# A change to a kernel

A Trainium2 kernel in raw Bass. Each change is traced through the code before it is run; then its result is given, and at the end why.

## The inputs

From the reference program:

~~~python
D_MODEL = 1024
BATCH = 1
SEQ = 2048
DEPTH = 1
CHUNK = 64
Q_BLOCK = 128
N_MEM = 256
EPS = 1e-6
ROPE_THETA = 500000.0
SB_HEADS = 8
SB_HEAD_DIM = D_MODEL // 16
SB_WIDTH = SB_HEADS * SB_HEAD_DIM
DF_HEADS = 4
DF_QK_DIM = D_MODEL // 32
DF_V_DIM = 2 * DF_QK_DIM
DF_WIDTH = DF_HEADS * DF_V_DIM
DF_ROT_DIMS = DF_QK_DIM // 4
MEM_HEADS = 4
MEM_HEAD_DIM = D_MODEL // 16
MEM_WIDTH = MEM_HEADS * MEM_HEAD_DIM
MIX_WIDTH = SB_WIDTH + DF_WIDTH + MEM_WIDTH
PROJ_SIZES = (SB_WIDTH, SB_WIDTH, SB_WIDTH, SB_WIDTH,
              2 * DF_HEADS * DF_QK_DIM, 2 * DF_HEADS * DF_QK_DIM,
              DF_WIDTH, DF_WIDTH,
              MEM_WIDTH, MEM_WIDTH)
PROJ_WIDTH = sum(PROJ_SIZES)
kernel_name = 'hymba_stickbreak_diffattn_memxattn_block'
_drawn_inputs = setup_inputs
def setup_inputs(seed: int = 0) -> dict:
    key = jax.random.key(seed)
    ks = jax.random.split(key, 12)
    f32 = jnp.float32
    x = jax.random.normal(ks[0], (BATCH, SEQ, D_MODEL), f32)
    mem = jax.random.normal(ks[1], (BATCH, N_MEM, D_MODEL), f32)
    offset = jax.random.randint(ks[2], (BATCH, 1), 0, 4096, dtype=jnp.int32)
    positions = (offset + jnp.arange(SEQ, dtype=jnp.int32)[None, :]).astype(jnp.int32)
    w_in = jax.random.normal(ks[3], (DEPTH, D_MODEL, PROJ_WIDTH), f32) * D_MODEL ** -0.5
    w_mem_kv = jax.random.normal(ks[4], (DEPTH, D_MODEL, 2 * MEM_WIDTH), f32) * D_MODEL ** -0.5
    w_out = jax.random.normal(ks[5], (DEPTH, MIX_WIDTH, D_MODEL), f32) * MIX_WIDTH ** -0.5
    g_pre = 1.0 + 0.02 * jax.random.normal(ks[6], (DEPTH, D_MODEL), f32)
    g_post = 1.0 + 0.02 * jax.random.normal(ks[7], (DEPTH, D_MODEL), f32)
    g_mem = 1.0 + 0.02 * jax.random.normal(ks[8], (DEPTH, D_MODEL), f32)
    g_subln = 1.0 + 0.02 * jax.random.normal(ks[9], (DEPTH, DF_V_DIM), f32)
    df_lambda = 0.1 * jax.random.normal(ks[10], (DEPTH, 4, DF_QK_DIM), f32)
    return {'x': x, 'mem': mem, 'positions': positions, 'w_in': w_in, 'w_mem_kv': w_mem_kv,
            'w_out': w_out, 'g_pre': g_pre, 'g_post': g_post, 'g_mem': g_mem,
            'g_subln': g_subln, 'df_lambda': df_lambda}
def setup_inputs(seed=0):
    import zlib
    import numpy as np
    out = dict(_drawn_inputs(seed))
    spreads = {}
    factors = {'g_post': 4.056, 'g_mem': 8.0, 'g_subln': 5.688, 'df_lambda': 4.744}
    for name, (base, spread) in spreads.items():
        noise = np.random.default_rng([zlib.crc32(name.encode()), seed]).standard_normal(out[name].shape)
        drawn = base * np.exp(spread * noise) if base else spread * noise
        out[name] = __import__('jax').numpy.asarray(drawn.astype(out[name].dtype))
    for name, factor in factors.items():
        out[name] = (out[name] * factor).astype(out[name].dtype)
    return out
~~~

## The kernel

This version passes the check below. Parts that the changes do not touch are left out, as marked.

~~~python
from contextlib import ExitStack
import math
import numpy as np
import concourse.bass as bass
from concourse import mybir
F32 = mybir.dt.float32
F32R = mybir.dt.float32r
BF16 = mybir.dt.bfloat16
I32 = mybir.dt.int32
ACT = mybir.ActivationFunctionType
ALU = mybir.AluOpType
AXX = mybir.AxisListType.X
P = 128
D = 1024
S = 2048
DC = D // P
SB = S // P
TQ = 512
NT = S // TQ
NMEM = 256
EPS = 1e-6
HD = 64
SB_H, DF_H, M_H = 8, 4, 4
DQ = 32
V_W = (SB_H + DF_H) * HD
WIDE, NARROW = 256, 128
N_V, N_G = V_W // WIDE, D // WIDE
C_SB = N_V + N_G
C_MK = C_SB + SB_H
C_M = C_MK + 4
C_DF = C_M + M_H // 2
NEG = -1e30
Z_MAX = 44.0
THETA = 500000.0
LAMBDA_INIT = 0.8 - 0.6 * math.exp(-0.3 * 0)
SB_STEPS = [(t, kb, max(0, kb - 4 * t)) for t in range(NT) for kb in range(4 * t + 4)]
N_ST = len(SB_STEPS)
SB_LAST = {t: max(i for i, s in enumerate(SB_STEPS) if s[0] == t) for t in range(NT)}
Z_BANK = (0, 1, 2, 3, 6)
PJ_BANK = (7, 6, 7, 7)
SB_PROJECT = ((1, 3), (2, 5), (3, 14))
SB_SPLIT = SB_PROJECT[-1][1] + 4
SB_MULS = [i for i, s in enumerate(SB_STEPS) if s[1] > 0]
DF_STEPS = [(t, kb, max(0, kb - 4 * t), m) for t in range(NT) for kb in range(4 * t + 4) for m in range(2)]
N_DF = len(DF_STEPS)
DF_UNITS = []
# ... lines 47 to 50 left out
N_UN = len(DF_UNITS)
def df_unit_range(t):
    idx = [u for u, x in enumerate(DF_UNITS) if x[1] == t]
    return idx[0], idx[-1] + 1
def df_order(final):
    out = [("u", u) for u in range(*df_unit_range(0))]
    step = 0
# ... lines 58 to 76 left out
DF_ORDER = {final: df_order(final) for final in (False, True)}
def build(nc, x, mem, positions, w_wide, w_narrow, w_out, g_pre, g_post, g_mem, g_subln,
          df_lambda, const_sq, const_col, out):
    ctx = ExitStack()
    with ctx:
        def sb(name, shape, dt, stack=ctx):
            return stack.enter_context(nc.sbuf_tensor(name, shape, dt))
        def sem(name):
            return ctx.enter_context(nc.semaphore(name))
        def dram(name, shape):
            return nc.dram_tensor(name, shape, F32, kind="Internal").ap()
# ... lines 88 to 104 left out
        ring = sb("ring", [P, 6, TQ], F32)
        v1 = sb("v1", [P, SB, HD + 1], F32)
        acc = sb("acc", [P, 2, 4, HD], F32)
        ps = ctx.enter_context(nc.psum_tensor("ps", [P, 8, 512], F32))
# ... lines 109 to 122 left out
                sb_s = sb("sb_s", [P, S], F32R, a)
                sb_ma = sb("sb_ma", [P, S], F32R, a)
                sb_mb = sb("sb_mb", [P, S], F32R, a)
                sp_hi = sb("sp_hi", [P, 2, TQ], F32R, a)
                sp_lo = sb("sp_lo", [P, 2, TQ], F32R, a)
# ... lines 128 to 154 left out
        def w_hi(cols, dc):
            return w_hl[:, dc * cols:(dc + 1) * cols]
        def w_lo(cols, dc):
            return w_hl[:, (DC + dc) * cols:(DC + dc + 1) * cols]
        def raw(cols, dc):
            return w_raw[:, dc * cols:(dc + 1) * cols]
# ... lines 161 to 164 left out
        def col(k, u, n=1):
            return small[:, 8 + 8 * k + 4 * u:8 + 8 * k + 4 * u + n]
# ... lines 167 to 173 left out
        pos_in, trig_ch, trig_val, trig_out = sem("pos_in"), sem("trig_ch"), sem("trig_val"), sem("trig_out")
        sp_ps, sp_act, sp_dve = sem("sp_ps"), sem("sp_act"), sem("sp_dve")
        sb_z, sb_e, sb_ln, sb_sp, sb_hi, sb_lo, sb_cum, sb_w, sb_o, sb_acc, sb_ch = (
            sem("sb_" + n) for n in ("z", "e", "ln", "sp", "hi", "lo", "cum", "w", "o", "acc", "ch"))
        sb_zero = sem("sb_zero")
        sb_v, sb_yout = sem("sb_v"), [sem("sb_yout0"), sem("sb_yout1")]
        mm_in, mm_sq, mm_ch, mm_ln, mm_y0, mm_h, mm_ps, mm_hi, mm_lo, mm_kv, mm_ka, mm_kd = (
            sem("mm_" + n) for n in ("in", "sq", "ch", "ln", "y0", "h", "ps", "hi", "lo", "kv", "ka", "kd"))
        m_pj, m_qhi, m_qlo = sem("m_pj"), sem("m_qhi"), sem("m_qlo")
# ... lines 183 to 201 left out
        v_rows = v_scr.rearrange("h (b p) d -> h p b d", p=P)
        w_raw_n = w_raw[:, 0:DC * NARROW]
        @block.sync
        def _(sp):
# ... lines 206 to 212 left out
            def load_x(t, u):
                sp.dma_start(xb[:, u, :], x[bass.ts(t, P), :]).then_inc(x_in[u], 16)
# ... lines 215 to 241 left out
            with sp.Fori(0, N_G - 1) as c:
                sp.wait_ge(w_lo_ok, c * DC + (N_V + 1) * DC)
                sp.dma_start(w_raw[:], w_wide[c + (N_V + 1)]).then_inc(w_raw_in, 16)
                store_gates(c)
            sp.wait_ge(w_lo_ok, C_SB * DC)
            sp.dma_start(w_raw_n, w_narrow[0]).then_inc(w_raw_in, 16)
            sp.wait_ge(trig_val, 2)
            sp.dma_start(rot_scr[0], turns[:]).then_inc(trig_out, 16)
            sp.dma_start(rot_scr[1], trig[:]).then_inc(trig_out, 16)
            store_gates(N_G - 1)
            for q in range(2):
                sp.wait_ge(vg_out[q], 1 + 32 * 4 * (N_V + N_G))
            sp.wait_ge(trig_out, 32)
            with sp.Fori(0, SB_H) as h:
                sp.wait_ge(sb_o, 1 + h * N_ST)
                sp.dma_start(v1[:, :, 0:HD], v_rows[h]).then_inc(sb_v, 16)
                sp.wait_ge(w_lo_ok, h * DC + (C_SB + 1) * DC)
                sp.dma_start(w_raw_n, w_narrow[h + 1]).then_inc(w_raw_in, 16)
                for t in range(NT):
                    sp.wait_ge(sb_acc, 1 + h * N_ST + (SB_LAST[t] + 1))
                    sp.dma_start(y_rows[t][:, :, bass.ts(h, HD)], acc[:, t % 2]).then_inc(sb_yout[t % 2], 16)
            sp.wait_ge(sb_acc, 1 + SB_H * N_ST)
            sp.dma_start(mem_g, g_mem.broadcast_to((P, D))).then_inc(mm_in, 16)
            sp.dma_start(mem_x, mem[0:P, :]).then_inc(mm_in, 16)
            sp.wait_ge(mm_h, 1)
            sp.dma_start(mem_x, mem[P:2 * P, :]).then_inc(mm_in, 16)
            for c in range(C_MK, C_M):
                sp.wait_ge(w_lo_ok, (c + 1) * DC)
                sp.dma_start(w_raw_n, w_narrow[c + 1 - C_SB]).then_inc(w_raw_in, 16)
            for p in range(2):
                sp.wait_ge(w_lo_ok, (C_M + p + 1) * DC)
                sp.dma_start(w_raw_n, w_narrow[C_M + p + 1 - C_SB]).then_inc(w_raw_in, 16)
                for qb in range(SB):
                    sp.wait_ge(m_y, p * SB + qb + 1)
                    c0 = (SB_H + DF_H + 2 * p) * HD
                    sp.dma_start(y_scr[qb * P:(qb + 1) * P, c0:c0 + 2 * HD].rearrange("p (a d) -> p a d", a=2),
                                 acc[:, qb % 2, 0:2, :]).then_inc(m_yout[qb % 2], 16)
            def differential(h, final):
                for n in range(NT):
                    sp.wait_ge(df_t1, 1 + h * NT + n)
                    sp.wait_ge(df_t2, 1 + h * NT + n)
                    sp.dma_start(w_raw[:, DC * NARROW:].rearrange("p (q s) -> p q s", q=2)[:, 0, :],
                                 rot_scr[0, :, n * TQ:(n + 1) * TQ]).then_inc(df_cs, 16)
                    sp.dma_start(w_raw[:, DC * NARROW:].rearrange("p (q s) -> p q s", q=2)[:, 1, :],
                                 rot_scr[1, :, n * TQ:(n + 1) * TQ]).then_inc(df_cs, 16)
                    if n == 0:
                        sp.wait_ge(df_o, 1 + h * N_DF)
                        sp.dma_start(v1[:, :, 0:HD], v_rows[h + SB_H]).then_inc(df_v, 16)
                if not final:
                    sp.wait_ge(w_lo_ok, h * DC + (C_DF + 1) * DC)
                    sp.dma_start(w_raw_n, w_narrow[h + (C_DF + 1 - C_SB)]).then_inc(w_raw_in, 16)
                for t in range(NT):
                    sp.wait_ge(df_yok, h * NT + (t + 1))
                    sp.dma_start(y_rows[t][:, :, bass.ds(h * HD + SB_H * HD, HD)], acc[:, t % 2]).then_inc(df_yout[t % 2], 16)
# ... lines 296 to 302 left out
            def load_y(t, u):
                sp.dma_start(yb[:, u, :], y_scr[bass.ts(t, P), :]).then_inc(o_in[u], 16)
                sp.dma_start(gb[:, u, :], gate_scr[bass.ts(t, P), :]).then_inc(o_in[u], 16)
            def load_xr(t, u):
                sp.dma_start(xr[:, u, :], x[bass.ts(t, P), :]).then_inc(o_xr[u], 16)
            def store(t, u):
                sp.wait_ge(o_fin, t + 1)
                sp.dma_start(out[bass.ts(t, P), :], ob[:, u, :]).then_inc(o_out[u], 16)
# ... lines 311 to 325 left out
        def _(pe):
# ... lines 327 to 353 left out
                            if b == 7 and r == 1 and dc < DC - 1:
                                mm.then_inc(w_free, 1)
                    mm.then_inc(vg_ps, 1)
            def project(c, n, bank, done):
                for dc in range(DC):
                    if n == 0:
                        pe.wait_ge(w_lo_ok, c * DC + (dc + 1))
                    cols = slice(n * TQ, (n + 1) * TQ)
                    pe.matmul(ps[:, bank, :], w_hi(NARROW, dc), ht_hi[:, dc, cols], start=(dc == 0), stop=False)
                    pe.matmul(ps[:, bank, :], w_hi(NARROW, dc), ht_lo[:, dc, cols], start=False, stop=False)
                    mm = pe.matmul(ps[:, bank, :], w_lo(NARROW, dc), ht_hi[:, dc, cols], start=False, stop=(dc == DC - 1))
                    if n == NT - 1 and dc < DC - 1:
                        mm.then_inc(w_free, 1)
                mm.then_inc(done, 1)
            def sb_scores(h, i):
                t, kb, j0 = SB_STEPS[i]
                if kb == 0:
                    pe.wait_ge(sp_act, h * 12 + 3 * (t + 1))
                    pe.wait_ge(sp_dve, h * 8 + 2 * (t + 1))
                if i >= 5:
                    pe.wait_ge(sb_w, h * N_ST + (i - 4))
                z = ps[:, Z_BANK[i % 5], j0 * P:TQ]
                cols = slice(t * TQ + j0 * P, (t + 1) * TQ)
                diag = kb >= 4 * t
                pe.matmul(z, sb_s[:, kb * P:(kb + 1) * P], sb_ma[:, cols], start=True, stop=False)
                mm = pe.matmul(z, sb_s[:, kb * P:(kb + 1) * P], sb_mb[:, cols], start=False, stop=True)
                if diag:
                    mm = pe.matmul(ps[:, Z_BANK[i % 5], j0 * P:(j0 + 1) * P], ident_b[:], sb_mask[:], start=False, stop=True,
                                   skip_group_check=True)
                mm.then_inc(sb_z, 1)
            def sb_sums(h, i):
                j0 = SB_STEPS[i][2]
                pe.wait_ge(sb_lo, h * N_ST + (i + 1))
                for part in (sp_hi, sp_lo):
                    mm = pe.matmul(ps[:, Z_BANK[i % 5], j0 * P:TQ], negtri[:], part[:, i % 2, j0 * P:TQ], start=False, stop=True,
                                   skip_group_check=True)
                mm.then_inc(sb_cum, 1)
            def sb_values(h, i):
                t, kb, j0 = SB_STEPS[i]
                if i == 0:
                    pe.wait_ge(sb_v, h * 16 + 16)
                pe.wait_ge(sb_acc, 1 + h * N_ST + max(0, i - 1))
                pe.wait_ge(sb_w, h * N_ST + (i + 1))
                for j in range(j0, 4):
                    mm = pe.matmul(ps[:, 4 + i % 2, j * (HD + 1):(j + 1) * (HD + 1)], ring[:, 3 + i % 2, j * P:(j + 1) * P],
                                   v1[:, kb, :], start=True, stop=True)
                mm.then_inc(sb_o, 1)
            pe.wait_ge(vg_ok, 8 * (N_V + N_G + 1))
            def stick(h, final):
                for i in range(N_ST + 4):
                    for n, at in SB_PROJECT:
                        if i == at:
                            if n >= 2:
                                pe.wait_ge(sp_act, h * 12 + 3 * (1 if n == 2 else 3))
                                pe.wait_ge(sp_dve, h * 8 + 2 * (1 if n == 2 else 3))
                            project(h + C_SB, n, PJ_BANK[n], sp_ps)
                    if i == N_ST and not final:
                        project(h + (C_SB + 1), 0, PJ_BANK[0], sp_ps)
                    if i < N_ST:
                        sb_scores(h, i)
                    if 3 <= i < N_ST + 3:
                        sb_sums(h, i - 3)
                    if i >= 4:
                        sb_values(h, i - 4)
            project(C_SB, 0, PJ_BANK[0], sp_ps)
            pe.wait_ge(sb_zero, 1)
            with pe.Fori(0, SB_H - 1) as h:
                stick(h, False)
            stick(SB_H - 1, True)
            for b in range(2):
                pe.wait_ge(mm_h, b + 1)
                for dc in range(DC):
# ... lines 426 to 534 left out
            def differential(h, final):
                for n in range(NT + 1):
                    if n < NT:
                        if n < 2:
                            pe.wait_ge(df_mx, 1 + h * N_UN)
                        else:
                            pe.wait_ge(df_x, h * NT + (n - 1))
                        project(h + C_DF, n, 2 + n % 2, df_pj)
                    if n >= 1:
                        k = n - 1
                        if k >= 2:
                            pe.wait_ge(df_t2, 1 + h * NT + (k - 1))
                        pe.wait_ge(df_x, h * NT + (k + 1))
                        pe.matmul(ps[:, k % 2, :], rotperm[:], ring[:, k % 2, :], start=True, stop=True).then_inc(df_px, 1)
                pe.wait_ge(df_rows0, h * 2 + 2)
                for what, k in DF_ORDER[final]:
                    if what == "u":
                        df_unit(h, k)
                    if what == "s":
                        df_scores(h, k)
                    if what == "p":
                        df_values(h, k)
# ... lines 557 to 595 left out
        def _(act):
            act.preload_act_table_set("natural_log_exp_and_others")
            def split_hi(c, cols, dc, free, whole=False):
                if dc == 0:
                    act.wait_ge(w_raw_in, c * 16 + 16)
                if free is not None:
                    done, value = free
                    if dc < DC - 1 and not whole:
                        act.wait_ge(w_free, c * (DC - 1) + (dc + 1 - (DC - 1)))
                    else:
                        act.wait_ge(done, value)
                nc.scalar.activation(w_hi(cols, dc), raw(cols, dc), ACT.Copy).then_inc(w_hi_ok, 1)
            def rsqrt_of(var, ln, y0, var_ok, n, ln_ok, y0_ok):
                act.wait_ge(var_ok, n)
                nc.scalar.activation(ln, var, ACT.Ln).then_inc(ln_ok, 1)
                act.wait_ge(ln_ok, n)
                nc.scalar.activation(y0, ln, ACT.Exp, scale=-0.5).then_inc(y0_ok, 1)
            def norm_square(t, u):
                act.wait_ge(x_in[u], (t - u) * 8 + 16)
                act.wait_ge(ht_ps, 1 + t - 1) if not isinstance(t, int) or t >= 2 else None
                nc.scalar.activation(hb[:, u, :], xb[:, u, :], ACT.Square, accum_out=col(0, u)).then_inc(x_sq, 1)
            def norm_hi(t, u):
                act.wait_ge(ht_ps, 1 + t + 1)
                for g in range(2):
                    nc.scalar.activation(ht_hi[:, 4 * g:4 * g + 4, bass.ts(t, P)],
                                         ps[:, 2 * u + g, :].rearrange("p (c s) -> p c s", c=4), ACT.Copy).then_inc(ht_hi_ok, 1)
# ... lines 622 to 646 left out
            def vg_last(c):
                return (vg_ps, c * 8)
            with act.Fori(0, N_V) as c:
                for b in range(8):
# ... lines 651 to 654 left out
                    act.wait_ge(vg_ps, c * 8 + (b + 1))
                    nc.scalar.activation(ring[:, b % 2, :], ps[:, b, :], ACT.Copy).then_inc(vg_ok, 1)
            def gates(c, cols):
                for b in range(8):
                    if b == 7:
                        for dc in range(DC):
                            split_hi(c + (N_V + 1), cols, dc, (vg_ps, c * 8 + (N_V * 8 + 8)), whole=cols == NARROW)
                    act.wait_ge(vg_ok, c * 8 + (N_V * 8 + 8 + b - 1))
                    act.wait_ge(vg_ps, c * 8 + (N_V * 8 + b + 1))
                    nc.scalar.activation(ring[:, 2 + b % 2, :], ps[:, b, :], ACT.Exp, scale=-1.0).then_inc(vg_e, 1)
            with act.Fori(0, N_G - 1) as c:
                gates(c, WIDE)
            gates(N_G - 1, NARROW)
            def sb_exp_z(h, i):
                j0 = SB_STEPS[i][2]
                if i >= 3:
                    act.wait_ge(sb_lo, h * N_ST + (i - 2))
                act.wait_ge(sb_z, h * N_ST + (i + 1))
                nc.scalar.activation(ring[:, i % 3, j0 * P:], ps[:, Z_BANK[i % 5], j0 * P:], ACT.Exp).then_inc(sb_e, 1)
            def sb_log(h, i):
                j0 = SB_STEPS[i][2]
                act.wait_ge(sb_e, h * N_ST + (i + 1))
                nc.scalar.activation(ring[:, i % 3, j0 * P:], ring[:, i % 3, j0 * P:], ACT.Ln, bias=1.0).then_inc(sb_ln, 1)
            def sb_exp_w(h, i):
                j0 = SB_STEPS[i][2]
                if i >= 2:
                    act.wait_ge(sb_o, 1 + h * N_ST + (i - 1))
                act.wait_ge(sb_cum, h * N_ST + (i + 1))
                nc.scalar.activation(ring[:, 3 + i % 2, j0 * P:], ps[:, Z_BANK[i % 5], j0 * P:], ACT.Exp).then_inc(sb_w, 1)
            act.wait_ge(trig_out, 32)
            for q in range(2):
                act.wait_ge(vg_out[q], 1 + 32 * 4 * (N_V + N_G))
            def sb_stack_hi(h, n, k):
                cols, bank = slice(n * TQ, (n + 1) * TQ), PJ_BANK[n]
                act.wait_ge(sp_ps, h * NT + (n + 1))
                if k == 0:
                    nc.scalar.activation(sb_ma[0:HD, cols], ps[0:HD, bank, :], ACT.Copy, scale=HD ** -0.5).then_inc(sp_act, 1)
                if k == 1:
                    nc.scalar.activation(sb_s[HD:P, cols], ps[HD:P, bank, :], ACT.Copy).then_inc(sp_act, 1)
                if k == 2:
                    nc.scalar.activation(sb_ma[HD:P, cols], ps[0:HD, bank, :], ACT.Copy, scale=HD ** -0.5).then_inc(sp_act, 1)
            def stick(h, final):
                for i in range(N_ST + 3):
                    if i == SB_PROJECT[0][1]:
                        for k in range(3):
                            sb_stack_hi(h, 1, k)
                    if 1 <= i <= N_ST:
                        sb_log(h, i - 1)
                    if i < N_ST:
                        sb_exp_z(h, i)
                    if i >= 3:
                        sb_exp_w(h, i - 3)
                    for n, at in SB_PROJECT[1:]:
                        if at <= i < at + 3:
                            sb_stack_hi(h, n, i - at)
                    if i == N_ST and not final:
                        for k in range(3):
                            sb_stack_hi(h + 1, 0, k)
                    if SB_SPLIT <= i < SB_SPLIT + DC:
                        split_hi(h + (C_SB + 1), NARROW, i - SB_SPLIT, (sp_ps, h * NT + NT))
            for k in range(3):
                sb_stack_hi(0, 0, k)
            with act.Fori(0, SB_H - 1) as h:
                stick(h, False)
            stick(SB_H - 1, True)
            for b in range(2):
                act.wait_ge(mm_in, 32 + 16 * b)
                if b:
# ... lines 723 to 725 left out
                if b:
                    act.wait_ge(mm_ch, 6)
                    nc.scalar.activation(col(2, 1), col(1, 1), ACT.Ln).then_inc(mm_ln, 1)
                    act.wait_ge(mm_ln, 2)
                    nc.scalar.activation(col(3, 1), col(2, 1), ACT.Exp, scale=-0.5).then_inc(mm_y0, 1)
                act.wait_ge(mm_ps, b + 1)
                for g in range(2):
                    nc.scalar.activation(mt_hi[:, 4 * g:4 * g + 4, b * P:(b + 1) * P],
                                         ps[:, g, :].rearrange("p (c s) -> p c s", c=4), ACT.Copy).then_inc(mm_hi, 1)
            for k in range(4):
                for dc in range(DC):
                    split_hi(C_MK + k + 1, NARROW, dc, (mm_kv, k + 1))
                act.wait_ge(mm_kv, k + 1)
                if k < 2:
                    nc.scalar.activation(km_hi[:, k, :], ps[:, 2 + k, 0:NMEM], ACT.Copy).then_inc(mm_ka, 1)
                else:
                    nc.scalar.activation(vm[:, :, (k - 2) * P:(k - 1) * P], ps[:, 2 * k:2 * k + 2, 0:P], ACT.Copy).then_inc(mm_ka, 1)
            for p in range(2):
                for n in range(NT):
# ... lines 745 to 774 left out
            def df_exp(h, i):
                j0 = DF_STEPS[i][2]
                act.wait_ge(df_o, 1 + h * N_DF + max(0, i - 2))
                act.wait_ge(df_z, h * N_DF + (i + 1))
                nc.scalar.activation(ring[:, i % 3, j0 * P:], ps[:, i % 2, j0 * P:], ACT.Exp, scale=DQ ** -0.5).then_inc(df_e, 1)
            def differential(h, final):
                for n in range(NT + 1):
                    if n < NT:
                        if n >= 2:
                            act.wait_ge(df_t1, 1 + h * NT + (n - 1))
                            act.wait_ge(df_px, h * NT + (n - 1))
                        act.wait_ge(df_pj, h * NT + (n + 1))
                        nc.scalar.activation(ring[:, n % 2, :], ps[:, 2 + n % 2, :], ACT.Copy).then_inc(df_x, 1)
                    if n >= 1:
                        df_place_hi(h, n - 1)
                for what, k in DF_ORDER[final]:
                    if what == "s":
                        df_exp(h, k)
                        if not final and 8 <= k < 8 + DC:
                            split_hi(h + (C_DF + 1), NARROW, k - 8, (df_pj, h * NT + NT))
                    if what == "l":
                        rsqrt_of(col(4, 0, 4), col(5, 0, 4), col(6, 0, 4), df_var, h * NT + (k + 1), df_ln, df_y0)
                    if what == "w":
                        act.wait_ge(wo_in[k % 2], 16 * (k // 2 + 1))
                        nc.scalar.activation(wo_hi[:, k, :], w_raw[:, (k % 2) * D:(k % 2 + 1) * D], ACT.Copy).then_inc(wo_hi_ok, 1)
# ... lines 800 to 831 left out
        def _(dve):
            def split_lo(c, cols, dc):
                dve.wait_ge(w_hi_ok, c * DC + (dc + 1))
                nc.vector.tensor_tensor(w_lo(cols, dc), raw(cols, dc), w_hi(cols, dc).bitcast(F32), ALU.subtract).then_inc(w_lo_ok, 1)
# ... lines 836 to 855 left out
            def norm_var(t, u):
                dve.wait_ge(x_sq, t + 1)
                nc.vector.tensor_scalar(col(1, u), col(0, u), 1.0 / D, EPS, ALU.mult, ALU.add).then_inc(x_var, 1)
            def norm_rows(t, u):
                dve.wait_ge(x_y0, t + 1)
                newton(col(1, u), col(3, u), col(4, u), col(5, u), x_nr, t * 4)
                nc.vector.scalar_tensor_tensor(out=hb[:, u, :], in0=xb[:, u, :], scalar=col(5, u), in1=gpre_b[:],
                                               op0=ALU.mult, op1=ALU.mult).then_inc(h_rows, 1)
# ... lines 864 to 913 left out
            def gates(c, cols):
                for b in range(8):
                    if b == 7:
                        for dc in range(DC):
                            split_lo(c + (N_V + 1), cols, dc)
                    e = ring[:, 2 + b % 2, :]
                    dve.wait_ge(vg_e, c * 8 + (b + 1))
                    nc.vector.tensor_scalar(e, e, 1.0, None, ALU.add).then_inc(vg_ch, 1)
                    dve.wait_ge(vg_ch, c * 16 + (2 * b + 1))
                    nc.vector.reciprocal(e, e).then_inc(vg_ch, 1)
                    dve.wait_ge(vg_out[b % 2], 1 + c * 128 + (128 * N_V + 32 * (b // 2)))
                    dve.wait_ge(vg_ch, c * 16 + (2 * b + 2))
                    nc.vector.tensor_tensor(ring[:, b % 2, :], ps[:, b, :], e, ALU.mult).then_inc(vg_ok, 1)
            with dve.Fori(0, N_G - 1) as c:
                gates(c, WIDE)
            gates(N_G - 1, NARROW)
            def sb_softplus(h, i):
                j0 = SB_STEPS[i][2]
                dve.wait_ge(sb_ln, h * N_ST + (i + 1))
                sp_ = ring[:, i % 3, j0 * P:]
                nc.vector.scalar_tensor_tensor(out=sp_, in0=sp_, scalar=Z_MAX, in1=ps[:, Z_BANK[i % 5], j0 * P:],
                                               op0=ALU.min, op1=ALU.max).then_inc(sb_sp, 1)
                if i >= 2:
                    dve.wait_ge(sb_cum, h * N_ST + (i - 1))
                dve.wait_ge(sb_sp, h * N_ST + (i + 1))
                nc.vector.tensor_copy(sp_hi[:, i % 2, j0 * P:], sp_).then_inc(sb_hi, 1)
            def sb_add(h, i):
                t, kb, j0 = SB_STEPS[i]
                o = ps[:, 4 + i % 2, 0:4 * (HD + 1)].rearrange("p (j d) -> p j d", j=4)[:, j0:, :]
                a = acc[:, t % 2, j0:, :]
                dve.wait_ge(sb_o, 1 + h * N_ST + (i + 1))
                if kb == 0:
                    dve.wait_ge(sb_yout[t % 2], 1 + h * 32 + (16 if t >= 2 else 0))
                    nc.vector.tensor_copy(a, o[:, :, 0:HD]).then_inc(sb_acc, 1)
                    return
                dve.wait_ge(sb_acc, 1 + h * N_ST + i)
                nc.vector.scalar_tensor_tensor(out=a, in0=o[:, :, HD:HD + 1].broadcast_to((P, 4 - j0, HD)), scalar=-1.0, in1=a,
                                               op0=ALU.add, op1=ALU.mult).then_inc(sb_ch, 1)
                dve.wait_ge(sb_ch, h * len(SB_MULS) + (5 + SB_MULS.index(i)))
                nc.vector.tensor_tensor(a, o[:, :, 0:HD], a, ALU.subtract).then_inc(sb_acc, 1)
            def sb_stack_lo(h, n, k):
                cols, bank = slice(n * TQ, (n + 1) * TQ), PJ_BANK[n]
                dve.wait_ge(sp_act, h * 12 + (3 * n + 3))
                if k == 0:
                    nc.vector.scalar_tensor_tensor(out=sb_mb[HD:P, cols], in0=ps[0:HD, bank, :], scalar=HD ** -0.5,
                                                   in1=sb_ma[0:HD, cols].bitcast(F32), op0=ALU.mult, op1=ALU.subtract).then_inc(sp_dve, 1)
                if k == 1:
                    nc.vector.tensor_tensor(sb_s[0:HD, cols], ps[HD:P, bank, :], sb_s[HD:P, cols].bitcast(F32),
                                            ALU.subtract).then_inc(sp_dve, 1)
            def stick(h, final):
                for i in range(N_ST + 5):
                    if i == SB_PROJECT[0][1] + 1:
                        for k in range(2):
                            sb_stack_lo(h, 1, k)
                    if i >= 5:
                        sb_add(h, i - 5)
                    if 1 <= i <= N_ST:
                        sb_softplus(h, i - 1)
                    for n, at in SB_PROJECT[1:]:
                        if at + 3 <= i < at + 5:
                            sb_stack_lo(h, n, i - at - 3)
                    if i == N_ST and not final:
                        for k in range(2):
                            sb_stack_lo(h + 1, 0, k)
                    if SB_SPLIT < i <= SB_SPLIT + DC:
                        split_lo(h + (C_SB + 1), NARROW, i - SB_SPLIT - 1)
            nc.vector.memset(sb_mb[0:HD, :].bitcast(F32), 0.0).then_inc(sb_zero, 1)
            for k in range(2):
                sb_stack_lo(0, 0, k)
            with dve.Fori(0, SB_H - 1) as h:
                stick(h, False)
            stick(SB_H - 1, True)
            for b in range(2):
                dve.wait_ge(mm_sq, b + 1)
                nc.vector.tensor_scalar(col(1, b), col(0, b), 1.0 / D, EPS, ALU.mult, ALU.add).then_inc(mm_ch, 1)
# ... lines 989 to 1087 left out
            def differential(h, final):
                for n in range(NT + 1):
                    if n < NT:
                        dve.wait_ge(df_x, h * NT + (n + 1))
                        if n == 0:
                            dve.wait_ge(df_cs, h * 128 + 32)
                            nc.vector.tensor_tensor(ring[:, 2, :], ring[:, 0, :], cos_c, ALU.mult).then_inc(df_t1, 1)
                            for m in range(2):
                                nc.vector.memset(df_m[m][96:P, :].bitcast(F32), 0.0).then_inc(df_rows0, 1)
                    if n >= 1:
                        df_rotate(h, n - 1)
                        if n < NT:
                            dve.wait_ge(df_cs, h * 128 + 32 * (n + 1))
                            nc.vector.tensor_tensor(ring[:, 2 + n % 2, :], ring[:, n % 2, :], cos_c, ALU.mult).then_inc(df_t1, 1)
                dve.wait_ge(df_lo, h * NT + NT)
                for what, k in DF_ORDER[final]:
                    if what == "u":
                        df_unit(h, k)
                    if what == "s" and not final and 9 <= k < 9 + DC:
                        split_lo(h + (C_DF + 1), NARROW, k - 9)
                    if what == "f":
                        df_end(h, k)
                    if what == "g":
                        df_norm(h, k)
                    if what == "w":
                        dve.wait_ge(wo_hi_ok, k + 1)
                        nc.vector.tensor_tensor(wo_lo[:, k, :], w_raw[:, (k % 2) * D:(k % 2 + 1) * D], wo_hi[:, k, :].bitcast(F32),
                                                ALU.subtract).then_inc(wo_lo_ok, 1)
# ... lines 1116 to 1125 left out
            def out_gate(t, u, value):
                dve.wait_ge(o_in[u], value)
                nc.vector.tensor_tensor(yb[:, u, :], yb[:, u, :], gb[:, u, :], ALU.mult).then_inc(o_yg, 1)
            def out_lo(t, u):
                for g in range(2):
                    dve.wait_ge(o_thi, t * 2 + (g + 1))
                    nc.vector.tensor_tensor(yt_lo[:, u, 4 * g:4 * g + 4, :], ps[:, 2 * u + g, :].rearrange("p (c s) -> p c s", c=4),
                                            yt_hi[:, u, 4 * g:4 * g + 4, :].bitcast(F32), ALU.subtract).then_inc(o_tlo, 1)
# ... lines 1134 to 1166 left out
        def _(pool):
            with pool.Fori(0, SB_H) as h:
                for i in range(N_ST):
                    j0 = SB_STEPS[i][2]
                    pool.wait_ge(sb_hi, h * N_ST + (i + 1))
                    pool.sem_inc(pool_go, 1)
                    nc.gpsimd.tensor_tensor(sp_lo[:, i % 2, j0 * P:], ring[:, i % 3, j0 * P:],
                                            sp_hi[:, i % 2, j0 * P:].bitcast(F32), ALU.subtract).then_inc(sb_lo, 1)
            def differential(h):
                for n in range(NT):
                    cols = slice(n * TQ, (n + 1) * TQ)
                    pool.wait_ge(df_lo, h * NT + (n + 1))
                    for m in range(2):
                        for k, (dst, q0, src) in enumerate(((df_s, DQ, 2 * DQ + m * DQ), (df_m, 2 * DQ, m * DQ))):
                            pool.wait_ge(df_pl_p, 1 + h * 16 + (4 * n + 2 * m + k))
                            pool.sem_inc(pool_go, 1)
                            nc.gpsimd.tensor_scalar(dst[m][q0:q0 + DQ, cols], lo_tmp[src:src + DQ, n % 2, :].bitcast(F32),
                                                    1.0, 0.0, ALU.mult, ALU.add).then_inc(df_pl_p, 1)
            with pool.Fori(0, DF_H) as h:
                differential(h)
            pool.wait_ge(df_t2, 1 + DF_H * NT)
            pool.wait_ge(w_lo_ok, (C_DF + DF_H) * DC)
            for dc in range(DC):
                if dc >= 2:
                    pool.wait_ge(wo_lo_ok, dc - 1)
                nc.gpsimd.dma_start(w_raw[:, (dc % 2) * D:(dc % 2 + 1) * D], w_out[dc * P:(dc + 1) * P, :]).then_inc(wo_in[dc % 2], 16)
def kernel(x, mem, positions, w_in, w_mem_kv, w_out, g_pre, g_post, g_mem, g_subln, df_lambda):
    import concourse.bacc as bacc
    from concourse.bass_utils import run_bass_kernel_spmd
    def tiled(cols):
        return np.ascontiguousarray(cols.reshape(DC, P, -1).transpose(1, 0, 2).reshape(P, -1))
# ... lines 1198 to 1200 left out
    part, at = {}, 0
    for name, n in zip(names, sizes):
        part[name] = w[:, at:at + n]
# ... lines 1204 to 1207 left out
    def head(q, k, h):
        return np.concatenate([part[q][:, h * HD:(h + 1) * HD], part[k][:, h * HD:(h + 1) * HD]], axis=1)
# ... lines 1210 to 1238 left out
    args = [nc.dram_tensor(n, a.shape, mybir.dt.from_np(a.dtype), kind="ExternalInput").ap() for n, a in arrays.items()]
    args.append(nc.dram_tensor("out_y", (S, D), F32, kind="ExternalOutput").ap())
# ... lines 1241 to 1244 left out
~~~

## The check

Each version is built for the chip and then run in the instruction-level simulator with its race detector on. The run must end, and the outputs must be finite and agree with the reference within bounds. A version can fail by a data race, a semaphore race, a deadlock, NaN or inf, wrong values, a read of memory that it has not written, or a refusal by the build. The simulator fills memory that was never written with NaN and refuses most reads of bytes that still belong to an earlier tile. The race detector takes semaphore waits and drains, with what follows from them, as order. Queue order serves between TensorE's matmuls and transposes, except in the row-tile case below; on another engine it does not order a compute instruction's write after an earlier compute instruction's read, whatever the distance. It also counts as data races, when nothing orders them, two engines on one PSUM bank and 32-partition quadrant, reads included; two matmuls from different row tiles of one tiling mode into one bank and quadrant; and two Pool instructions in which different Q7 cores both read or both write the same 16 partitions, the cores being counted from each operand's start partition. A wait on an engine's compute instruction covers its earlier compute instructions. Most reads of SBUF or PSUM bytes last written under another tensor's name are refused, padding included.

## Change 1, to the kernel above

~~~diff
--- before.py
+++ after.py
@@ -37,9 +37,9 @@
 N_ST = len(SB_STEPS)
 SB_LAST = {t: max(i for i, s in enumerate(SB_STEPS) if s[0] == t) for t in range(NT)}
 Z_BANK = (0, 1, 2, 3, 6)
-PJ_BANK = (7, 6, 7, 7)
-SB_PROJECT = ((1, 3), (2, 5), (3, 14))
-SB_SPLIT = SB_PROJECT[-1][1] + 4
+SB_LEAD = 5
+SB_PROJECT = ((0, 2, 5), (0, 3, 12), (1, 0, 27), (1, 1, 34))
+SB_SPLIT = 18
 SB_MULS = [i for i, s in enumerate(SB_STEPS) if s[1] > 0]
 DF_STEPS = [(t, kb, max(0, kb - 4 * t), m) for t in range(NT) for kb in range(4 * t + 4) for m in range(2)]
 N_DF = len(DF_STEPS)
@@ -252,14 +252,24 @@
             for q in range(2):
                 sp.wait_ge(vg_out[q], 1 + 32 * 4 * (N_V + N_G))
             sp.wait_ge(trig_out, 32)
-            with sp.Fori(0, SB_H) as h:
-                sp.wait_ge(sb_o, 1 + h * N_ST)
-                sp.dma_start(v1[:, :, 0:HD], v_rows[h]).then_inc(sb_v, 16)
+            def load_v(h, first, end):
+                sp.dma_start(v1[:, first:end, 0:HD], v_rows[h][:, first:end, :]).then_inc(sb_v, 16)
+            def stick(h, more):
                 sp.wait_ge(w_lo_ok, h * DC + (C_SB + 1) * DC)
                 sp.dma_start(w_raw_n, w_narrow[h + 1]).then_inc(w_raw_in, 16)
                 for t in range(NT):
+                    if t == NT - 1 and more:
+                        sp.wait_ge(sb_o, h * N_ST + (1 + SB_STEPS.index((NT - 1, 4, 0))))
+                        load_v(h + 1, 0, 4)
+                        sp.wait_ge(sb_o, h * N_ST + (1 + N_ST))
+                        load_v(h + 1, 4, SB)
                     sp.wait_ge(sb_acc, 1 + h * N_ST + (SB_LAST[t] + 1))
                     sp.dma_start(y_rows[t][:, :, bass.ts(h, HD)], acc[:, t % 2]).then_inc(sb_yout[t % 2], 16)
+            load_v(0, 0, 4)
+            load_v(0, 4, SB)
+            with sp.Fori(0, SB_H - 1) as h:
+                stick(h, True)
+            stick(SB_H - 1, False)
             sp.wait_ge(sb_acc, 1 + SB_H * N_ST)
             sp.dma_start(mem_g, g_mem.broadcast_to((P, D))).then_inc(mm_in, 16)
             sp.dma_start(mem_x, mem[0:P, :]).then_inc(mm_in, 16)
@@ -354,8 +364,8 @@
                             if b == 7 and r == 1 and dc < DC - 1:
                                 mm.then_inc(w_free, 1)
                     mm.then_inc(vg_ps, 1)
-            def project(c, n, bank, done):
-                for dc in range(DC):
+            def project(c, n, bank, done, part=None):
+                for dc in range(DC) if part is None else range(2 * part, 2 * part + 2):
                     if n == 0:
                         pe.wait_ge(w_lo_ok, c * DC + (dc + 1))
                     cols = slice(n * TQ, (n + 1) * TQ)
@@ -364,12 +374,14 @@
                     mm = pe.matmul(ps[:, bank, :], w_lo(NARROW, dc), ht_hi[:, dc, cols], start=False, stop=(dc == DC - 1))
                     if n == NT - 1 and dc < DC - 1:
                         mm.then_inc(w_free, 1)
-                mm.then_inc(done, 1)
+                if part in (None, 3):
+                    mm.then_inc(done, 1)
             def sb_scores(h, i):
-                t, kb, j0 = SB_STEPS[i]
+                t, kb, j0 = SB_STEPS[i % N_ST]
                 if kb == 0:
-                    pe.wait_ge(sp_act, h * 12 + 3 * (t + 1))
-                    pe.wait_ge(sp_dve, h * 8 + 2 * (t + 1))
+                    n = i // N_ST * NT + t + 1
+                    pe.wait_ge(sp_act, h * 12 + 3 * n)
+                    pe.wait_ge(sp_dve, h * 8 + 2 * n)
                 if i >= 5:
                     pe.wait_ge(sb_w, h * N_ST + (i - 4))
                 z = ps[:, Z_BANK[i % 5], j0 * P:TQ]
@@ -382,44 +394,52 @@
                                    skip_group_check=True)
                 mm.then_inc(sb_z, 1)
             def sb_sums(h, i):
-                j0 = SB_STEPS[i][2]
+                j0 = SB_STEPS[i % N_ST][2]
                 pe.wait_ge(sb_lo, h * N_ST + (i + 1))
                 for part in (sp_hi, sp_lo):
                     mm = pe.matmul(ps[:, Z_BANK[i % 5], j0 * P:TQ], negtri[:], part[:, i % 2, j0 * P:TQ], start=False, stop=True,
                                    skip_group_check=True)
                 mm.then_inc(sb_cum, 1)
             def sb_values(h, i):
-                t, kb, j0 = SB_STEPS[i]
-                if i == 0:
-                    pe.wait_ge(sb_v, h * 16 + 16)
+                t, kb, j0 = SB_STEPS[i % N_ST]
+                if i % N_ST == 0:
+                    pe.wait_ge(sb_v, h * 32 + (32 * (i // N_ST) + 16))
+                if i == SB_STEPS.index((1, 4, 0)):
+                    pe.wait_ge(sb_v, h * 32 + 32)
                 pe.wait_ge(sb_acc, 1 + h * N_ST + max(0, i - 1))
                 pe.wait_ge(sb_w, h * N_ST + (i + 1))
                 for j in range(j0, 4):
-                    mm = pe.matmul(ps[:, 4 + i % 2, j * (HD + 1):(j + 1) * (HD + 1)], ring[:, 3 + i % 2, j * P:(j + 1) * P],
+                    mm = pe.matmul(ps[:, 4 + i % 2, j * (HD + 1):(j + 1) * (HD + 1)], ring[:, 4 + i % 2, j * P:(j + 1) * P],
                                    v1[:, kb, :], start=True, stop=True)
                 mm.then_inc(sb_o, 1)
             pe.wait_ge(vg_ok, 8 * (N_V + N_G + 1))
-            def stick(h, final):
-                for i in range(N_ST + 4):
-                    for n, at in SB_PROJECT:
+            def sb_slot(h, i, more):
+                for ahead, n, at in SB_PROJECT:
+                    if at <= i < at + 4 and (more or not ahead):
                         if i == at:
-                            if n >= 2:
-                                pe.wait_ge(sp_act, h * 12 + 3 * (1 if n == 2 else 3))
-                                pe.wait_ge(sp_dve, h * 8 + 2 * (1 if n == 2 else 3))
-                            project(h + C_SB, n, PJ_BANK[n], sp_ps)
-                    if i == N_ST and not final:
-                        project(h + (C_SB + 1), 0, PJ_BANK[0], sp_ps)
-                    if i < N_ST:
-                        sb_scores(h, i)
-                    if 3 <= i < N_ST + 3:
-                        sb_sums(h, i - 3)
-                    if i >= 4:
-                        sb_values(h, i - 4)
-            project(C_SB, 0, PJ_BANK[0], sp_ps)
+                            k = ahead * NT + n
+                            pe.wait_ge(sp_act, h * 12 + 3 * k)
+                            pe.wait_ge(sp_dve, h * 8 + 2 * k)
+                        project(h + (C_SB + ahead), n, 7, sp_ps, i - at)
+                if more or i < N_ST:
+                    sb_scores(h, i)
+                if 3 <= i and (more or i < N_ST + 3):
+                    sb_sums(h, i - 3)
+                if 4 <= i and (more or i < N_ST + 4):
+                    sb_values(h, i - 4)
+            for n in range(2):
+                if n:
+                    pe.wait_ge(sp_act, 3)
+                    pe.wait_ge(sp_dve, 2)
+                project(C_SB, n, 7, sp_ps)
             pe.wait_ge(sb_zero, 1)
+            for i in range(SB_LEAD):
+                sb_slot(0, i, True)
             with pe.Fori(0, SB_H - 1) as h:
-                stick(h, False)
-            stick(SB_H - 1, True)
+                for i in range(SB_LEAD, SB_LEAD + N_ST):
+                    sb_slot(h, i, True)
+            for i in range(SB_LEAD, SB_LEAD + N_ST):
+                sb_slot(SB_H - 1, i, False)
             for b in range(2):
                 pe.wait_ge(mm_h, b + 1)
                 for dc in range(DC):
@@ -666,57 +686,53 @@
                 gates(c, WIDE)
             gates(N_G - 1, NARROW)
             def sb_exp_z(h, i):
-                j0 = SB_STEPS[i][2]
-                if i >= 3:
-                    act.wait_ge(sb_lo, h * N_ST + (i - 2))
+                j0 = SB_STEPS[i % N_ST][2]
+                if i >= 4:
+                    act.wait_ge(sb_lo, h * N_ST + (i - 3))
                 act.wait_ge(sb_z, h * N_ST + (i + 1))
-                nc.scalar.activation(ring[:, i % 3, j0 * P:], ps[:, Z_BANK[i % 5], j0 * P:], ACT.Exp).then_inc(sb_e, 1)
+                nc.scalar.activation(ring[:, i % 4, j0 * P:], ps[:, Z_BANK[i % 5], j0 * P:], ACT.Exp).then_inc(sb_e, 1)
             def sb_log(h, i):
-                j0 = SB_STEPS[i][2]
+                j0 = SB_STEPS[i % N_ST][2]
                 act.wait_ge(sb_e, h * N_ST + (i + 1))
-                nc.scalar.activation(ring[:, i % 3, j0 * P:], ring[:, i % 3, j0 * P:], ACT.Ln, bias=1.0).then_inc(sb_ln, 1)
+                nc.scalar.activation(ring[:, i % 4, j0 * P:], ring[:, i % 4, j0 * P:], ACT.Ln, bias=1.0).then_inc(sb_ln, 1)
             def sb_exp_w(h, i):
-                j0 = SB_STEPS[i][2]
+                j0 = SB_STEPS[i % N_ST][2]
                 if i >= 2:
                     act.wait_ge(sb_o, 1 + h * N_ST + (i - 1))
                 act.wait_ge(sb_cum, h * N_ST + (i + 1))
-                nc.scalar.activation(ring[:, 3 + i % 2, j0 * P:], ps[:, Z_BANK[i % 5], j0 * P:], ACT.Exp).then_inc(sb_w, 1)
+                nc.scalar.activation(ring[:, 4 + i % 2, j0 * P:], ps[:, Z_BANK[i % 5], j0 * P:], ACT.Exp).then_inc(sb_w, 1)
+            def sb_stack_hi(h, n, k):
+                cols = slice(n % NT * TQ, (n % NT + 1) * TQ)
+                act.wait_ge(sp_ps, h * NT + (n + 1))
+                dst, src, scale = ((sb_ma[0:HD, cols], ps[0:HD, 7, :], HD ** -0.5), (sb_s[HD:P, cols], ps[HD:P, 7, :], 1.0),
+                                   (sb_ma[HD:P, cols], ps[0:HD, 7, :], HD ** -0.5))[k]
+                nc.scalar.activation(dst, src, ACT.Copy, scale=scale).then_inc(sp_act, 1)
+            def sb_slot(h, i, more):
+                if 1 <= i and (more or i <= N_ST):
+                    sb_log(h, i - 1)
+                if more or i < N_ST:
+                    sb_exp_z(h, i)
+                if 3 <= i and (more or i < N_ST + 3):
+                    sb_exp_w(h, i - 3)
+                for ahead, n, at in SB_PROJECT:
+                    if at + 4 <= i < at + 6 and (more or not ahead):
+                        for k in (0, 1) if i == at + 4 else (2,):
+                            sb_stack_hi(h, ahead * NT + n, k)
+                if SB_SPLIT <= i < SB_SPLIT + DC:
+                    split_hi(h + (C_SB + 1), NARROW, i - SB_SPLIT, (sp_ps, h * NT + NT))
             act.wait_ge(trig_out, 32)
             for q in range(2):
                 act.wait_ge(vg_out[q], 1 + 32 * 4 * (N_V + N_G))
-            def sb_stack_hi(h, n, k):
-                cols, bank = slice(n * TQ, (n + 1) * TQ), PJ_BANK[n]
-                act.wait_ge(sp_ps, h * NT + (n + 1))
-                if k == 0:
-                    nc.scalar.activation(sb_ma[0:HD, cols], ps[0:HD, bank, :], ACT.Copy, scale=HD ** -0.5).then_inc(sp_act, 1)
-                if k == 1:
-                    nc.scalar.activation(sb_s[HD:P, cols], ps[HD:P, bank, :], ACT.Copy).then_inc(sp_act, 1)
-                if k == 2:
-                    nc.scalar.activation(sb_ma[HD:P, cols], ps[0:HD, bank, :], ACT.Copy, scale=HD ** -0.5).then_inc(sp_act, 1)
-            def stick(h, final):
-                for i in range(N_ST + 3):
-                    if i == SB_PROJECT[0][1]:
-                        for k in range(3):
-                            sb_stack_hi(h, 1, k)
-                    if 1 <= i <= N_ST:
-                        sb_log(h, i - 1)
-                    if i < N_ST:
-                        sb_exp_z(h, i)
-                    if i >= 3:
-                        sb_exp_w(h, i - 3)
-                    for n, at in SB_PROJECT[1:]:
-                        if at <= i < at + 3:
-                            sb_stack_hi(h, n, i - at)
-                    if i == N_ST and not final:
-                        for k in range(3):
-                            sb_stack_hi(h + 1, 0, k)
-                    if SB_SPLIT <= i < SB_SPLIT + DC:
-                        split_hi(h + (C_SB + 1), NARROW, i - SB_SPLIT, (sp_ps, h * NT + NT))
-            for k in range(3):
-                sb_stack_hi(0, 0, k)
+            for n in range(2):
+                for k in range(3):
+                    sb_stack_hi(0, n, k)
+            for i in range(SB_LEAD):
+                sb_slot(0, i, True)
             with act.Fori(0, SB_H - 1) as h:
-                stick(h, False)
-            stick(SB_H - 1, True)
+                for i in range(SB_LEAD, SB_LEAD + N_ST):
+                    sb_slot(h, i, True)
+            for i in range(SB_LEAD, SB_LEAD + N_ST):
+                sb_slot(SB_H - 1, i, False)
             for b in range(2):
                 act.wait_ge(mm_in, 32 + 16 * b)
                 if b:
@@ -928,9 +944,9 @@
                 gates(c, WIDE)
             gates(N_G - 1, NARROW)
             def sb_softplus(h, i):
-                j0 = SB_STEPS[i][2]
+                j0 = SB_STEPS[i % N_ST][2]
                 dve.wait_ge(sb_ln, h * N_ST + (i + 1))
-                sp_ = ring[:, i % 3, j0 * P:]
+                sp_ = ring[:, i % 4, j0 * P:]
                 nc.vector.scalar_tensor_tensor(out=sp_, in0=sp_, scalar=Z_MAX, in1=ps[:, Z_BANK[i % 5], j0 * P:],
                                                op0=ALU.min, op1=ALU.max).then_inc(sb_sp, 1)
                 if i >= 2:
@@ -952,37 +968,36 @@
                 dve.wait_ge(sb_ch, h * len(SB_MULS) + (5 + SB_MULS.index(i)))
                 nc.vector.tensor_tensor(a, o[:, :, 0:HD], a, ALU.subtract).then_inc(sb_acc, 1)
             def sb_stack_lo(h, n, k):
-                cols, bank = slice(n * TQ, (n + 1) * TQ), PJ_BANK[n]
+                cols = slice(n % NT * TQ, (n % NT + 1) * TQ)
                 dve.wait_ge(sp_act, h * 12 + (3 * n + 3))
                 if k == 0:
-                    nc.vector.scalar_tensor_tensor(out=sb_mb[HD:P, cols], in0=ps[0:HD, bank, :], scalar=HD ** -0.5,
+                    nc.vector.scalar_tensor_tensor(out=sb_mb[HD:P, cols], in0=ps[0:HD, 7, :], scalar=HD ** -0.5,
                                                    in1=sb_ma[0:HD, cols].bitcast(F32), op0=ALU.mult, op1=ALU.subtract).then_inc(sp_dve, 1)
                 if k == 1:
-                    nc.vector.tensor_tensor(sb_s[0:HD, cols], ps[HD:P, bank, :], sb_s[HD:P, cols].bitcast(F32),
+                    nc.vector.tensor_tensor(sb_s[0:HD, cols], ps[HD:P, 7, :], sb_s[HD:P, cols].bitcast(F32),
                                             ALU.subtract).then_inc(sp_dve, 1)
-            def stick(h, final):
-                for i in range(N_ST + 5):
-                    if i == SB_PROJECT[0][1] + 1:
-                        for k in range(2):
-                            sb_stack_lo(h, 1, k)
-                    if i >= 5:
-                        sb_add(h, i - 5)
-                    if 1 <= i <= N_ST:
-                        sb_softplus(h, i - 1)
-                    for n, at in SB_PROJECT[1:]:
-                        if at + 3 <= i < at + 5:
-                            sb_stack_lo(h, n, i - at - 3)
-                    if i == N_ST and not final:
-                        for k in range(2):
-                            sb_stack_lo(h + 1, 0, k)
-                    if SB_SPLIT < i <= SB_SPLIT + DC:
-                        split_lo(h + (C_SB + 1), NARROW, i - SB_SPLIT - 1)
+            def sb_slot(h, i, more):
+                if i >= 5:
+                    sb_add(h, i - 5)
+                if 1 <= i and (more or i <= N_ST):
+                    sb_softplus(h, i - 1)
+                for ahead, n, at in SB_PROJECT:
+                    if at + 5 <= i < at + 7 and (more or not ahead):
+                        sb_stack_lo(h, ahead * NT + n, i - at - 5)
+                if SB_SPLIT < i <= SB_SPLIT + DC:
+                    split_lo(h + (C_SB + 1), NARROW, i - SB_SPLIT - 1)
+            dve.wait_ge(trig_out, 32)
             nc.vector.memset(sb_mb[0:HD, :].bitcast(F32), 0.0).then_inc(sb_zero, 1)
-            for k in range(2):
-                sb_stack_lo(0, 0, k)
+            for n in range(2):
+                for k in range(2):
+                    sb_stack_lo(0, n, k)
+            for i in range(SB_LEAD):
+                sb_slot(0, i, True)
             with dve.Fori(0, SB_H - 1) as h:
-                stick(h, False)
-            stick(SB_H - 1, True)
+                for i in range(SB_LEAD, SB_LEAD + N_ST):
+                    sb_slot(h, i, True)
+            for i in range(SB_LEAD, SB_LEAD + N_ST):
+                sb_slot(SB_H - 1, i, False)
             for b in range(2):
                 dve.wait_ge(mm_sq, b + 1)
                 nc.vector.tensor_scalar(col(1, b), col(0, b), 1.0 / D, EPS, ALU.mult, ALU.add).then_inc(mm_ch, 1)
@@ -1167,10 +1182,10 @@
         def _(pool):
             with pool.Fori(0, SB_H) as h:
                 for i in range(N_ST):
-                    j0 = SB_STEPS[i][2]
+                    j0 = SB_STEPS[i % N_ST][2]
                     pool.wait_ge(sb_hi, h * N_ST + (i + 1))
                     pool.sem_inc(pool_go, 1)
-                    nc.gpsimd.tensor_tensor(sp_lo[:, i % 2, j0 * P:], ring[:, i % 3, j0 * P:],
+                    nc.gpsimd.tensor_tensor(sp_lo[:, i % 2, j0 * P:], ring[:, i % 4, j0 * P:],
                                             sp_hi[:, i % 2, j0 * P:].bitcast(F32), ALU.subtract).then_inc(sb_lo, 1)
             def differential(h):
                 for n in range(NT):
~~~

### Trace

1. The diff in order.
- Constants: `SB_PROJECT` becomes (ahead, n, at), `SB_LEAD = 5`, `SB_SPLIT = 18`, and `PJ_BANK` is gone, so every projection that took its bank from it now uses PSUM bank 7.
- SP: the v1 load is split into blocks 0:4 and 4:16. Both halves increment `sb_v` by 16. The wait on `sb_o` moves, and the last head is peeled.
- PE: `project` runs in quarters. Slots i=5..44 per head, with steps 40..44 belonging to the next head. The `sb_v` waits become 32h+16 and 32h+32. Weights are read from ring slots 4,5.
- ACT: z ring of four slots, w ring slots 4,5, stacks at at+4 and at+5.
- DVE: same slots, stacks at at+5 and at+6, and a new wait on `trig_out`.
- Pool: reads ring `i % 4`.

2. Counts. `N_ST` = 4+8+12+16 = 40; t=1 starts at 4, t=2 at 12, t=3 at 24. 40 is a multiple of 5, 4 and 2, so `Z_BANK[i % 5]`, `ring[i % 4]` and `4 + i % 2` run on across heads: step 40 of head h has the same places as step 0 of head h+1. Ring has 6 slots (`[P, 6, TQ]`), and slots 0-3 and 4-5 fit.

3. Is a z ring slot overwritten too soon? `act.wait_ge(sb_lo, h * N_ST + (i - 3))` at i=4 asks for 1, which is Pool's step 0. Pool is the last reader, behind `sb_hi`, which is behind the softplus. At i=40 it asks for 40h+37, step 36, the same slot 0. The w slots ask for `sb_o` at 1+40h+(i-1), so step i-2 has been read. The `vg_out` wait before the lead frees the gate tiles. Closed.

4. Bank 7. Quarters run at slots 5-8, 12-15, 27-30 and 34-37. Each start waits for `sp_act` 12h+3k and `sp_dve` 8h+2k, with k = 2, 3, 4, 5, which are exactly the stacks done before. `start=(dc == 0)` falls in the first quarter only, and the matmuls in between use other banks, so no bits in bank 7 are cleared. ACT finishes three stacks before DVE's `sp_act` wait of 12h+3n+3. Closed by those waits.

5. Are next-head stacks written over live keys? Head h+1, n=0 overwrites `sb_s` columns 0:512, last read by scores i=27 (t=3, kb=3). ACT stacks them after `sp_ps` from PE slot 30, which follows those matmuls in PE order. n=1 covers kb 4..7, last read at i=31, while its projection ends in slot 37. n=2 and n=3 follow in the next head's slots, after i=39. The query columns of t=0 and t=1 are finished far earlier. Closed.

6. Deadlock around step 40 and step 12. Scores 40 wait for `sp_act` 12h+15, from ACT slots 31,32, and `sp_dve` 8h+10, from DVE slots 32,33; all precede slot 40. Scores 44 wait for 12h+18 and 8h+12, from ACT 38,39 and DVE 39,40. PE slot 12 needs DVE slot 11, whose softplus of step 10 needs `sb_ln` from ACT slot 11, itself needing only PE slots up to 11. No cycle.

7. Weight split. The n=3 projection ends in slot 15. ACT splits at slots 18..25 behind `w_free` and `sp_ps` 4h+4, DVE at 19..26, and the next project in slot 27 waits `w_lo_ok` dc by dc. `w_free` still gets seven increments, as each dc<7 falls in one quarter. SP's raw load waits for the preceding `w_lo_ok`. Closed.

8. Values and adds. `sb_values(40)` waits for `sb_acc` at 1+40h+39, so the add of step 38 has freed bank 4. `sb_add` covers only i-5 = 0..39, so `SB_STEPS[i]` stays in bounds. The t=0 add of the next head waits for `sb_yout[0]` at 1+32(h+1), two stores of head h. The t=3 store on SP comes after `sb_o` 40h+41 and `sb_acc` 40h+41, neither depending on next-head adds. Closed.

9. v1 overwriting. `SB_STEPS.index((NT - 1, 4, 0))` = 28, so SP waits for `sb_o` 40h+29. With its base of one, that covers values step 27, the last use of blocks 0:4. The second load waits for 40h+41, all 40 steps. Overwriting is ordered. The removed `sb_o` wait for head 0 asked only for the base value 1; its setter is in left-out lines, and no read by PE precedes it.

10. Who guarantees that blocks 0:4 have landed? At the start SP issues
`load_v(0, 0, 4)`
`load_v(0, 4, SB)`
with nothing between. Both do `.then_inc(sb_v, 16)`. PE's first values step does
`pe.wait_ge(sb_v, h * 32 + (32 * (i // N_ST) + 16))`, here 16, and then reads `v1[:, 0, :]`.
After both DMAs `sb_v` is 32, and 16 is reached halfway. Which increments make the 16? The Trainium skill's DMA page states that completion is not FIFO per issuing engine, and that two DMAs in flight sharing one semaphore can fill each other's count, with stale partitions seen on the chip. So the second load's increments can meet the wait meant for the first. The SP queue does not put the increments of these two loads in order.

11. Is there a hidden order? SP waits on nothing between the two loads. The second load needs no step of PE. PE's wait for 32 comes only at step 8, `if i == SB_STEPS.index((1, 4, 0))`, after steps 0..7 have read blocks 0..3. Nothing on PE before step 0 covers the first load. The suspicion stands.

12. Later heads: the first load for h+1 is issued after step 27, the second after `sb_o` 40h+41, reached when values 39 is done. PE then waits in slot 44 for `sb_v` 32h+48. SP never waits for `sb_v`, so the first load is not formally complete when the second is issued. The same wait can be met by either. In time the first will usually be long finished, but head 0 has no such distance at issue.

13. Do other shared semaphores have this form? `trig_out` is awaited at 32, both stores together. `df_cs` pairs are awaited at 32, and the next pair waits for `df_t1`. `mm_in` is awaited at 32 before `mm_h` releases the third load. `sb_yout`, `wo_in`, `x_in` and `vg_out` alternate over two semaphores. None is a threshold inside two unordered loads, so the `sb_v` wait is a new form.

14. DVE prologue: the memset of `sb_mb` now follows `trig_out` 32, and PE waits for `sb_zero`. Left-out lines hold the tensor placement and the memory phase; these are not judged.

15. Weighing: ring slots, banks, stacks and counts close. The one fault is the intermediate wait on `sb_v`, with two unordered DMA increments able to satisfy it, from head 0 on. It is a property of the ordering, whatever the simulated times, and the same gap leaves the v1 read unordered with its first load. The forecast is a semaphore race on `sb_v`, with a data race on v1 as the next possible name for it.

Verdict before the run: it fails with a semaphore race (chance of passing: 10 in 100).

### Result

The version failed with a semaphore race.

~~~text
SemaphoreRace: PE (I-1303) waits for semaphore $142 sb_v >= 16, which can be met by SP (I-390) (incremented it to 16) and also by SP (I-391) (incremented it to 32): on hardware the wait may pass after either.
~~~

## Why change 1 failed

Another version passed the same check. Against the failing version:

~~~diff
--- before.py
+++ after.py
@@ -176,7 +176,7 @@
         sb_z, sb_e, sb_ln, sb_sp, sb_hi, sb_lo, sb_cum, sb_w, sb_o, sb_acc, sb_ch = (
             sem("sb_" + n) for n in ("z", "e", "ln", "sp", "hi", "lo", "cum", "w", "o", "acc", "ch"))
         sb_zero = sem("sb_zero")
-        sb_v, sb_yout = sem("sb_v"), [sem("sb_yout0"), sem("sb_yout1")]
+        sb_v, sb_yout = [sem("sb_v0"), sem("sb_v1")], [sem("sb_yout0"), sem("sb_yout1")]
         mm_in, mm_sq, mm_ch, mm_ln, mm_y0, mm_h, mm_ps, mm_hi, mm_lo, mm_kv, mm_ka, mm_kd = (
             sem("mm_" + n) for n in ("in", "sq", "ch", "ln", "y0", "h", "ps", "hi", "lo", "kv", "ka", "kd"))
         m_pj, m_qhi, m_qlo = sem("m_pj"), sem("m_qhi"), sem("m_qlo")
@@ -253,7 +253,7 @@
                 sp.wait_ge(vg_out[q], 1 + 32 * 4 * (N_V + N_G))
             sp.wait_ge(trig_out, 32)
             def load_v(h, first, end):
-                sp.dma_start(v1[:, first:end, 0:HD], v_rows[h][:, first:end, :]).then_inc(sb_v, 16)
+                sp.dma_start(v1[:, first:end, 0:HD], v_rows[h][:, first:end, :]).then_inc(sb_v[first > 0], 16)
             def stick(h, more):
                 sp.wait_ge(w_lo_ok, h * DC + (C_SB + 1) * DC)
                 sp.dma_start(w_raw_n, w_narrow[h + 1]).then_inc(w_raw_in, 16)
@@ -403,9 +403,9 @@
             def sb_values(h, i):
                 t, kb, j0 = SB_STEPS[i % N_ST]
                 if i % N_ST == 0:
-                    pe.wait_ge(sb_v, h * 32 + (32 * (i // N_ST) + 16))
+                    pe.wait_ge(sb_v[0], h * 16 + (16 * (i // N_ST) + 16))
                 if i == SB_STEPS.index((1, 4, 0)):
-                    pe.wait_ge(sb_v, h * 32 + 32)
+                    pe.wait_ge(sb_v[1], h * 16 + 16)
                 pe.wait_ge(sb_acc, 1 + h * N_ST + max(0, i - 1))
                 pe.wait_ge(sb_w, h * N_ST + (i + 1))
                 for j in range(j0, 4):
~~~

SP issues `load_v(0, 0, 4)` and `load_v(0, 4, SB)` back to back. Both end in `.then_inc(sb_v, 16)`, and no wait stands between them. PE's first values step, i = 0, waits for `h * 32 + (32 * (i // N_ST) + 16)` = 16 and then reads `v1[:, 0, :]`. The total of both loads is 32, so 16 is an intermediate value. The message names exactly this: the wait for 16 can be met by I-390 or by I-391.

The rule comes from the message and from the Trainium skill's page on DMA. Completion is not FIFO per issuing engine, and two DMAs in flight on one semaphore can fill each other's count. PE waits for 32 only at step 8, after steps 0 to 7 have read blocks 0 to 3.

In the original kernel one load per head added 16. The next load waited for `sb_o` at `1 + h * N_ST`, which PE reaches only after its own `sb_v` wait, so the threshold had one possible source.

The repair makes two semaphores, picks one with `sb_v[first > 0]`, and waits on each at its own multiple of 16. A later load on either semaphore is issued only after PE has used the earlier one, so this is a cure.

A chip would be exposed too: that page reports stale partitions on trn2 from this pattern. This kernel on a chip is not run.

The trace in hindsight. The forecast was right. Step 10 decided it, by setting the two adjacent loads against the wait for 16, and step 11 closed the search for a hidden order by recounting that the wait for 32 comes at step 8. Step 9 leaned on left-out lines for the base value of `sb_o`, and step 14 left tensor placement unjudged. The result settles the doubt about head 0. Step 12's claim for later heads, a wait for 32h+48 with both loads possibly in flight, follows from the code but is not named by the message. The closures of banks, ring slots, stacks and deadlock are supported by the passing version, which changes only `sb_v`.

To carry over. When one DMA load is split into parts that a consumer awaits separately, check whether both parts can be in flight on one semaphore. If they can, a threshold below their joint total proves nothing about the first part, so each needs its own semaphore, or the second issue must wait for the first part's full count or for a step that follows the consumer's wait.
